# A change to a kernel

A Trainium2 kernel in raw Bass. Each change is traced through the code before it is run; then its result is given, and at the end why.

## The inputs

From the reference program:

~~~python
D_MODEL = 1024
BATCH = 1
SEQ = 256
DEPTH = 2
ATT_HEADS = 4
D_ATT = D_MODEL // 2
ATT_DV = D_ATT // ATT_HEADS
ATT_DK = ATT_DV // 2
CC_CH = D_MODEL // 4
CC_GROUPS = 4
CC_K = 31
SC_CH = D_MODEL // 4
SC_K = 3
D_MIX = D_ATT + CC_CH + SC_CH
Q_COLS = ATT_HEADS * 2 * ATT_DK
K_COLS = ATT_HEADS * 2 * ATT_DK
V_COLS = ATT_HEADS * ATT_DV
CC_COLS = 2 * CC_CH
SC_COLS = 3 * SC_CH
D_IN = Q_COLS + K_COLS + V_COLS + CC_COLS + SC_COLS
D_FF = ((8 * D_MODEL // 3 + 255) // 256) * 256
MEM_LEN = 256
XA_HEADS = 4
XA_HD = D_MODEL // XA_HEADS
Q_BLOCK = 128
EPS = 1e-6
kernel_name = "hymba_style_diffattn_conformer_shortconv_hybrid"
_drawn_inputs = setup_inputs
def setup_inputs(seed: int = 0) -> dict:
    key = jax.random.key(seed)
    ks = iter(jax.random.split(key, 40))
    def nrm(shape, scale):
        return jax.random.normal(next(ks), shape, jnp.float32) * scale
    def gain(shape):
        return 1.0 + nrm(shape, 0.02)
    L, D, F = DEPTH, D_MODEL, D_FF
    return {
        "x": nrm((BATCH, SEQ, D), 1.0),
        "mem": nrm((BATCH, MEM_LEN, D), 1.0),
        "ffn1_norm": gain((L, D)),
        "ffn1_w_gate": nrm((L, D, F), D ** -0.5),
        "ffn1_w_up": nrm((L, D, F), D ** -0.5),
        "ffn1_w_down": nrm((L, F, D), F ** -0.5),
        "mix_norm": gain((L, D)),
        "w_in": nrm((L, D, D_IN), D ** -0.5),
        "lam_q1": nrm((L, ATT_DK), 0.1),
        "lam_k1": nrm((L, ATT_DK), 0.1),
        "lam_q2": nrm((L, ATT_DK), 0.1),
        "lam_k2": nrm((L, ATT_DK), 0.1),
        "diff_subln": gain((L, ATT_DV)),
        "cc_dw": nrm((L, CC_K, CC_CH), CC_K ** -0.5),
        "cc_dw_b": nrm((L, CC_CH), 0.01),
        "cc_ln_g": gain((L, CC_CH)),
        "cc_ln_b": nrm((L, CC_CH), 0.01),
        "sc_dw": nrm((L, SC_K, SC_CH), SC_K ** -0.5),
        "w_out": nrm((L, D_MIX, D), D_MIX ** -0.5),
        "xa_norm": gain((L, D)),
        "mem_norm": gain((L, D)),
        "xa_wq": nrm((L, D, XA_HEADS * XA_HD), D ** -0.5),
        "xa_wkv": nrm((L, D, 2 * XA_HEADS * XA_HD), D ** -0.5),
        "xa_wo": nrm((L, XA_HEADS * XA_HD, D), D ** -0.5),
        "ffn2_norm": gain((L, D)),
        "ffn2_w_gate": nrm((L, D, F), D ** -0.5),
        "ffn2_w_up": nrm((L, D, F), D ** -0.5),
        "ffn2_w_down": nrm((L, F, D), F ** -0.5),
        "final_norm": gain((D,)),
    }
def setup_inputs(seed=0):
    import zlib
    import numpy as np
    out = dict(_drawn_inputs(seed))
    spreads = {}
    factors = {'ffn1_norm': 3.739,
     'lam_q1': 3.103,
     'lam_k2': 2.801,
     'diff_subln': 4.854,
     'cc_dw_b': 7.347,
     'cc_ln_g': 6.607,
     'cc_ln_b': 8.0,
     'xa_norm': 8.0,
     'mem_norm': 8.0,
     'ffn2_norm': 6.05,
     'final_norm': 2.745}
    for name, (base, spread) in spreads.items():
        noise = np.random.default_rng([zlib.crc32(name.encode()), seed]).standard_normal(out[name].shape)
        drawn = base * np.exp(spread * noise) if base else spread * noise
        out[name] = __import__('jax').numpy.asarray(drawn.astype(out[name].dtype))
    for name, factor in factors.items():
        out[name] = (out[name] * factor).astype(out[name].dtype)
    return out
~~~

## The kernel

This version passes the check below. Parts that the changes do not touch are left out, as marked.

~~~python
from contextlib import ExitStack
import concourse.bass as bass
from concourse import mybir
F32 = mybir.dt.float32
F32R = mybir.dt.float32r
BF16 = mybir.dt.bfloat16
ALU = mybir.AluOpType
ACT = mybir.ActivationFunctionType
AX_X = mybir.AxisListType.X
P = 128
EPS = 1e-6
NORMS = ("ffn1_norm", "mix_norm", "xa_norm", "ffn2_norm", "mem_norm")
D, T, L, F = 1024, 256, 2, 2816
# ... lines 14 to 16 left out
KD = D // P
TT = T // P
N = 512
CF = P
STEPS = F // CF
LAST = STEPS - 1
# ... lines 23 to 25 left out
SLOTS_H = 4
# ... lines 27 to 29 left out
FFN_BLOCKS = 3 * STEPS
MIDDLE = 11 + 8 + 4 + 4 + 4
NB = 2 * FFN_BLOCKS + MIDDLE
# ... lines 33 to 37 left out
        stage = f"ffn{f + 1}"
        for ks in head_parts(4 * l + 3 * f):
# ... lines 40 to 50 left out
    for stage, n in (("in", NIN), ("kv", NKV), ("out", NOUT), ("q", NQ), ("o", NO)):
# ... lines 52 to 55 left out
INDEX = {name: i for i, (name, width) in enumerate(RING_BLOCKS)}
def ring_places():
    place, before, at = [], [], 0
    for i, (_, w) in enumerate(RING_BLOCKS):
        at = 0 if at + w > RING else at
# ... lines 61 to 79 left out
K_ID = 0
K_MEAN = K_ID + P
K_DIST = K_MEAN + P
NCONST = K_DIST + TT * T
MASKED = 1e38
class Signals:
    def __init__(self, sem, events):
        self.sem, self.order, self.n, self.next = sem, {e: i for i, e in enumerate(events)}, len(events), 0
# ... lines 88 to 94 left out
def hymba_kernel(nc, x_d, mem_d, memT_d, w_d, par_d, const_d, fin_d, out_d):
    ctx = ExitStack()
    with ctx:
        def sb(name, shape, dt=F32):
            return ctx.enter_context(nc.sbuf_tensor(name, shape, dt))
        def sem(name):
            return ctx.enter_context(nc.semaphore(name))
# ... lines 102 to 106 left out
        x = sb("x", [P, TT, D])
        a = sb("a", [P, KD, 2, T], F32R)
        a_hi, a_lo = a[:, :, 0, :], a[:, :, 1, :]
        m_hi = sb("m_hi", [P, KD, T], F32R)
        m_lo = sb("m_lo", [P, KD, T], F32R)
        hT_hi = sb("hT_hi", [P, SLOTS_H, T], F32R)
        hT_lo = sb("hT_lo", [P, SLOTS_H, T], F32R)
        const = sb("const", [P, NCONST])
        ident = const[:, K_ID:K_ID + P]
# ... lines 116 to 121 stand in the diff
        var = sb("var", [P, TT])
        rinv = sb("rinv", [P, TT])
        ssm = sb("ssm", [P, TT])
        rmem = sb("rmem", [P, TT])
        junk = sb("junk", [P, D], BF16)
        zqk = sb("zqk", [P, 2, TT, N])
# ... lines 128 to 135 left out
        diag = scratch[:, 6 * T:7 * T]
        rinv_bc = scratch[:, 7 * T:8 * T]
        v_sb = sb("v_sb", [P, TT, N])
        u_sb = sb("u_sb", [P, TT, CC])
        gbc = sb("gbc", [P, TT, N])
# ... lines 141 to 146 left out
        acc = sb("acc", [P, 2, T])
# ... lines 148 to 155 left out
        kx = sb("kx", [P, TT, D])
        m_raw = kx[:, :, :].rearrange("p t n -> p (t n)").rearrange("p (k m) -> p k m", k=KD)
        vx = sb("vx", [P, TT, D])
        kxT = sb("kxT", [P, KD, T])
# ... lines 160 to 172 left out
        fing = gbc[:, :, :].rearrange("p t n -> p (t n)")
        y = vx
        GG = ctx.enter_context(nc.psum_tensor("G", [P, 4, N], F32))
        G = [GG[:, i, :] for i in range(4)]
        DB = [ctx.enter_context(nc.psum_tensor(f"D{i}", [P, N], F32)) for i in range(4)]
# ... lines 178 to 184 stand in the diff
        s_par = sem("params_loaded")
        s_mraw = sem("memT_loaded")
        s_out = sem("out_stored")
        w_in = [sem(f"w_loaded{i}") for i in range(LOADS)]
# ... lines 189 to 192 left out
        s_zero = sem("zeros_set")
# ... lines 194 to 201 left out
        s_rinv = sem("rinv_ready")
        s_diag = sem("diag_ready")
        s_bc = sem("rinv_in_psum")
        s_rbc = sem("rinv_broadcast")
        s_tail = sem("tail_copied")
        s_sum = sem("gate_up_summed")
        s_gu = sem("gate_up_scaled")
        s_silu = sem("silu_ready")
# ... lines 210 to 217 stand in the diff
        conv_act = signals("conv_act", ["sig", "uT", "gbc", "sT", "gbT", "std", "schi", "cchi"])
        conv_dve = signals("conv_dve", ["u", "gch", "acc", "sq", "sclo", "norm", "cclo"])
        conv_pool = signals("conv_pool", ["sc"])
        units = range(TT * HEADS)
# ... lines 222 to 239 left out
        for s_, first in ((xa_pe, "S2"), (xa_act, "pT1")):
# ... lines 241 to 243 left out
            s_.order = {e: i for i, e in enumerate(order)}
        XA_SPLITS = {4: (("o", 1), ("o", 2)), 6: (("o", 3),), 8: (("ffn2", ("gu", 0, 0, 4)),)}
# ... lines 246 to 249 left out
        def part(i):
            return slice(PLACE[i], PLACE[i] + RING_BLOCKS[i][1])
        def heads(l, stage):
            return [i for i, ((bl, bs, n), _) in enumerate(RING_BLOCKS)
                    if (bl, bs) == (l, stage) and (n in (0, 1, 2, 3) if stage in ("in", "q") else n[0] == "gu" and n[1] < 2)]
        def after_ffn(l, f):
            return heads(l, "in") if f == 0 else heads(l + 1, "ffn1") if l + 1 < L else []
# ... lines 257 to 265 stand in the diff
        def chunk(l, f, c):
            return 2 * STEPS * l + STEPS * f + c + 1
        def gain(norm, k):
            c = C_GAIN + 8 * NORMS.index(norm) + k
# ... lines 270 to 272 left out
        def tok(t):
            return slice(t * P, (t + 1) * P)
        def xT(k):
            bank, c = (G[2], DB[0], DB[2])[k // 2 if k < 4 else 2], (k - 4) // 2 if k > 5 else 0
            if k % 2:
                bank = (G[3], DB[1], DB[3])[k // 2 if k < 4 else 2]
            return bank[:, c * T:(c + 1) * T]
        def kv_banks(ch):
            return G[0:2] if ch % 2 == 0 else DB[2:4]
        block = ctx.enter_context(nc.Block())
        @block.sync
        def _(sp):
            def source(i):
# ... lines 286 to 291 left out
                base = l * NB + (0 if stage == "ffn1" else FFN_BLOCKS + MIDDLE)
# ... lines 293 to 303 left out
            def load(i):
                if BEFORE[i]:
                    sp.wait_ge(s_lo, BEFORE[i])
                src = source(i)
                n = src.shape[1]
                sp.dma_start(w_raw[:, part(i)].rearrange("p (a n) -> p a n", a=n), src).then_inc(w_in[i % LOADS], 16)
            def load_par(l):
                if l:
                    sp.wait_ge(s_alo, 32 * l)
                    sp.dma_start(par[:, 0:C_SUB], par_d[l:l + 1].rearrange("a p n -> (a p) n")[:, 0:C_SUB]
                                 ).then_inc(s_gain, 16)
                sp.dma_start(par[:, C_SUB:], par_d[l:l + 1].rearrange("a p n -> (a p) n")[:, C_SUB:]
                             ).then_inc(s_par, 16)
            for i, ((l, stage, n), _) in enumerate(RING_BLOCKS):
                load(i)
                if i in (1, 3, 5):
                    q = (i + 1) // 2
                    sp.dma_start(x[:, :, 2 * P * q:2 * P * (q + 1)],
                                 x_d[:, 2 * P * q:2 * P * (q + 1)].rearrange("(t p) n -> p t n", p=P)
                                 ).then_inc(s_x[q], 16)
                if i == 7:
                    sp.dma_start(const[:, K_MEAN:K_DIST], const_d[:, K_MEAN:K_DIST]).then_inc(s_mean, 16)
                if (l, stage, n) == (0, "ffn1", ("down", 0)):
                    load_par(0)
                if (stage, n) == ("ffn1", ("down", 4)):
                    sp.dma_start(m_raw, memT_d).then_inc(s_mraw, 16)
                if (stage, n) == ("ffn1", ("down", 5)):
                    sp.dma_start(vx[:, :, :], mem_d.rearrange("(t p) n -> p t n", p=P)).then_inc(s_mem, 16)
# ... lines 332 to 342 stand in the diff
            def rsqrt(out, mean_sq, v, n):
# ... lines 344 to 350 stand in the diff
            nc.gpsimd.memset(s_pad[:, :, :], 0.0)
            nc.gpsimd.memset(eps[:, :], EPS).then_inc(s_init, 1)
            pool.wait_ge(s_x[3], 16)
            pool.dma_start(const[:, K_DIST:], const_d[:, K_DIST:]).then_inc(s_const, 16)
            pool.drain()
            def norm(l, phase):
                pool.wait_ge(s_ssq, l * 4 + phase + 1)
                nc.gpsimd.tensor_tensor(var[:, :], ssq[:, 0, :], ssq[:, 1, :], ALU.add)
                pool.drain()
                rsqrt(rinv[:, :], var[:, :], var[:, :], TT).then_inc(s_rinv, 1)
            product = kxT[:, 0:2, :]
            def taps(out, src, weights_at, n, ks):
                table = par[:, weights_at:weights_at + 2 * n].rearrange("p (c j) -> p c j", c=2)
                for j in ks:
                    w = table[:, :, j:j + 1].to_broadcast([P, 2, T])
                    nc.gpsimd.tensor_tensor(out if j == ks[0] else product, src[:, :, j:j + T], w, ALU.mult)
                    if j != ks[0]:
                        pool.drain()
                        nc.gpsimd.tensor_tensor(out, out, product, ALU.add)
                    pool.drain()
            for l in range(L):
                norm(l, 0)
                pool.drain()
                pool.wait_ge(s_ssm, l + 1)
                rsqrt(rmem[:, :], ssm[:, :], var[:, :], TT).then_inc(s_rmem, 1)
                pool.drain()
                norm(l, 1)
                pool.wait_ge(conv_act.sem, conv_act.at(l, "gbT"))
                taps(accs[:, :, :], s_pad, C_SCW, KS, range(KS))
                nc.gpsimd.tensor_tensor(accs[:, :, :], accs[:, :, :], gbT[:, :, :], ALU.mult
                                        ).then_inc(conv_pool.sem, conv_pool.one("sc"))
                for t in range(TT):
                    pool.wait_ge(att_dve.sem, att_dve.at(l, f"sso{t}"))
                    nc.gpsimd.tensor_tensor(varo[:, t, :], sso[:, t, :], over_dv[:, 0:HEADS], ALU.mult)
                    pool.drain()
                    rsqrt(ro[:, t, :], varo[:, t, :], varo[:, t, :], HEADS
# ... lines 387 to 393 stand in the diff
            def split_block(i):
                if BEFORE[i]:
                    act.wait_ge(s_blk, BEFORE[i])
                act.wait_ge(w_in[i % LOADS], 16 * (i // LOADS + 1))
                A(w_hi[:, part(i)], w_raw[:, part(i)], ACT.Copy).then_inc(s_hi, 1)
            def split(l, stage, n):
                split_block(INDEX[l, stage, n] if stage[:3] == "ffn" else INDEX[l, stage, 0] + n)
            def a_hi_part(q, ks):
                for k in ks:
# ... lines 403 to 405 left out
                    A(a_hi[:, k, :], xT(k), ACT.Copy, scale=gain(NORMS[q % 4], k)).then_inc(s_ahi, 1)
            def squares(q, n):
                for t in range(TT):
                    act.drain()
                    if q:
                        act.wait_ge(s_xup, 4 * (q - 1) + 2 * n + t + 1)
                    elif t == 0:
                        act.wait_ge(s_x[2 * n], 16)
                        act.wait_ge(s_x[2 * n + 1], 16)
                    last = A(junk[:, 0:N], x[:, t, n * N:(n + 1) * N], ACT.Square, scale=D ** -0.5,
                             accum_out=ssq[:, n, t:t + 1])
                if n == 1:
                    last.then_inc(s_ssq, 1)
            def norm_start(q):
                squares(q, 0)
                a_hi_part(q, range(4))
                squares(q, 1)
                a_hi_part(q, range(4, 8))
            def first_norm():
                parts = head_parts(0)
                for p, ks in enumerate(parts):
                    a_hi_part(0, range(*ks))
# ... lines 428 to 442 stand in the diff
                A(tail[:, :, :], GG[:, 2 * (c % 2):2 * (c % 2) + 2, T:], ACT.Copy).then_inc(s_tail, 1)
            def silu(l, f, c):
                act.wait_ge(s_gu, chunk(l, f, c))
                A(sg[:, :], gu[:, 0, :], ACT.Silu).then_inc(s_silu, 1)
            def hidden_hi(l, f, c):
                act.wait_ge(s_h, chunk(l, f, c))
                A(hT_hi[:, c % SLOTS_H, :], hT[:, :], ACT.Copy).then_inc(s_hhi, 1)
            def broadcast(l, f):
                act.wait_ge(s_bc, 2 * l + f + 1)
                A(rinv_bc[:, :], DB[0][:, 0:T], ACT.Copy, scale=float(CC)).then_inc(s_rbc, 1)
            def memory_hi(l, k):
                act.wait_ge(s_mraw, 16 * l + 16)
                A(m_hi[:, k, :], m_raw[:, k, :], ACT.Copy, scale=gain("mem_norm", k)).then_inc(s_mhi, 1)
            def memory_squares(l, t):
                act.drain()
                act.wait_ge(s_mem, 16 * l + 16)
                last = A(junk[:, :], vx[:, t, :], ACT.Square, scale=D ** -0.5, accum_out=ssm[:, t:t + 1])
                if t == TT - 1:
                    last.then_inc(s_ssm, 1)
            def ffn(l, f):
# ... lines 463 to 465 left out
                else:
                    norm_start(4 * l + 3 * f)
                    split(l, stage, ("gu", 2, 0, 8))
                    split(l, stage, ("down", 0))
                    copy_tail(l, f, 0)
                    broadcast(l, f)
                    silu(l, f, 0)
                    hidden_hi(l, f, 0)
                for c in range(1, STEPS):
                    copy_tail(l, f, c)
# ... lines 476 to 496 stand in the diff
                    if f == 0 and 15 <= c < 17:
                        memory_squares(l, c - 15)
            def mixer(l):
                norm_start(4 * l + 1)
                split(l, "in", 4)
                act.wait_ge(s_rinv, l * 4 + 2)
                act.wait_ge(s_blk, INDEX[l, "in", 0] + 4)
                for t in range(TT):
                    last = A(sig[:, t, :], G[t][:, CC:2 * CC], ACT.Sigmoid, scale=rinv[:, t:t + 1])
# ... lines 506 to 508 left out
                A(u_pad[:, :, KC - 1:], DB[0][:, :].rearrange("p (c t) -> p c t", c=2), ACT.Copy
# ... lines 510 to 512 left out
                for t in range(TT):
                    last = A(gbc[:, t, :], G[2 + t][:, :], ACT.Copy, scale=rinv[:, t:t + 1])
# ... lines 515 to 518 left out
                A(s_pad[:, :, KS - 1:], DB[1][:, :].rearrange("p (c t) -> p c t", c=2), ACT.Copy
# ... lines 520 to 542 left out
                A(elam[:, :], lam2[:, :], ACT.Exp).then_inc(att_act.sem, att_act.one("elam"))
                act.wait_ge(s_rmem, l + 1)
                def exp(u):
                    W = P * (u // HEADS + 1)
                    act.wait_ge(att_dve.sem, att_dve.at(l, f"max{u}"))
                    for c in range(2):
                        last = A(e_sb[:, u % 2, c, 0:W], s_sb[:, c, 0:W], ACT.Exp, scale=SCALE,
                                 bias=nmx[:, u % 2, c:c + 1], accum_out=den[:, u % 2, c:c + 1])
# ... lines 551 to 558 left out
                for u in units:
                    split(l, "kv", u + 2)
                    if u == 5:
                        act.wait_ge(conv_pe.sem, conv_pe.at(l, "var"))
                        A(std[:, :], DB[3][:, 0:T], ACT.Sqrt, bias=eps[:, 0:1]).then_inc(conv_act.sem, conv_act.one("std"))
                    if u + 1 < len(units):
                        exp(u + 1)
                    if u == 5:
                        act.wait_ge(conv_pool.sem, conv_pool.at(l, "sc"))
                        A(a_hi[:, A_SC:A_SC + 2, :], accs[:, :, :], ACT.Copy).then_inc(conv_act.sem, conv_act.one("schi"))
                    if u == 7:
                        act.wait_ge(conv_dve.sem, conv_dve.at(l, "norm"))
                        for c in range(2):
                            A(sq[:, c, :], acc[:, c, :], ACT.Silu, scale=col(C_LNG + c), bias=col(C_LNB + c))
                        act.drain()
                        A(a_hi[:, A_CC:A_CC + 2, :], sq[:, :, :], ACT.Copy).then_inc(conv_act.sem, conv_act.one("cchi"))
# ... lines 575 to 594 left out
                def o_hi(t):
                    act.wait_ge(att_pe.sem, att_pe.at(l, f"oT{t}"))
                    A(a_hi[:, A_ATT:, tok(t)], G[2 + t][:, :].rearrange("p (h t) -> p h t", h=HEADS), ACT.Copy,
                      scale=gsub[:, 0:1]).then_inc(att_act.sem, att_act.one(f"oT{t}"))
# ... lines 599 to 608 left out
            def cross(l):
                norm_start(4 * l + 2)
                split(l, "q", 4)
                act.wait_ge(s_rinv, l * 4 + 3)
                def hq_copy(ch):
                    act.wait_ge(s_blk, INDEX[l, "q", 0] + 2 * ch + 4)
                    for t in range(TT):
                        last = A(hq[:, t, ch * N:(ch + 1) * N], G[2 * ch + t][:, :], ACT.Copy,
                                 scale=rinv[:, t:t + 1])
# ... lines 618 to 624 left out
                def exp(u):
                    act.wait_ge(xa_dve.sem, xa_dve.at(l, f"max{u}"))
                    A(e_x[:, u % 2, :], G[0][:, 0:T], ACT.Exp, scale=XSCALE, bias=nmx[:, u % 2, 0:1],
                      accum_out=den[:, u % 2, 0:1]).then_inc(xa_act.sem, xa_act.one(f"exp{u}"))
                def oT_hi(u):
                    h, t = u // 2, u % 2
                    act.wait_ge(xa_pe.sem, xa_pe.at(l, f"oT{u}"))
                    A(a_hi[:, 2 * h:2 * h + 2, tok(t)], G[3][:, 0:T].rearrange("p (k t) -> p k t", k=2),
                      ACT.Copy).then_inc(xa_act.sem, xa_act.one(f"oT{u}"))
# ... lines 634 to 661 left out
                for i in heads(l, "ffn2")[1:]:
                    split_block(i)
# ... lines 664 to 666 left out
            A(junk[:, 0:8], eps[:, :], ACT.Silu)
            for l in range(L):
                act.wait_ge(s_gain, 16 * l + 16)
                ffn(l, 0)
                act.wait_ge(s_par, 16 * l + 16)
# ... lines 672 to 684 stand in the diff
            def split_block(i):
                dve.wait_ge(s_hi, i)
                V.tensor_tensor(w_lo[:, part(i)], w_raw[:, part(i)], w_hi[:, part(i)].bitcast(F32), ALU.subtract
                                ).then_inc(s_lo, 1)
            def split(l, stage, n):
                split_block(INDEX[l, stage, n] if stage[:3] == "ffn" else INDEX[l, stage, 0] + n)
            def a_lo_part(q, ks):
                for k in ks:
                    dve.wait_ge(s_ahi, 8 * q + k + 1)
                    V.scalar_tensor_tensor(a_lo[:, k, :], xT(k), gain(NORMS[q % 4], k),
                                           a_hi[:, k, :].bitcast(F32), ALU.mult, ALU.subtract).then_inc(s_alo, 1)
            def x_update(n, factor):
                for t in range(TT):
                    xs = x[:, t, n * N:(n + 1) * N]
                    V.scalar_tensor_tensor(xs, DB[2 * n + t][:, :], factor, xs, ALU.mult, ALU.add
                                           ).then_inc(s_xup, 1)
            def first_half(q):
                dve.wait_ge(s_half, q + 1)
                x_update(0, FACTORS[q % 4])
            def second_half(q):
                dve.wait_ge(s_blk, last_of(q // 4, LAST_STAGES[q % 4]) + 1)
                x_update(1, FACTORS[q % 4])
            def norm_lo(q):
                a_lo_part(q, range(0, 2))
                second_half(q - 1)
                a_lo_part(q, range(2, 8))
            def first_norm():
                dve.wait_ge(w_in[0], 16)
                V.tensor_copy(w_hi[:, part(0)], w_raw[:, part(0)])
                dve.drain()
                V.tensor_tensor(w_lo[:, part(0)], w_raw[:, part(0)], w_hi[:, part(0)].bitcast(F32), ALU.subtract
                                ).then_inc(s_lo, 1)
                dve.wait_ge(s_gain, 16)
                parts = head_parts(0)
                for p, ks in enumerate(parts):
                    a_lo_part(0, range(*ks))
# ... lines 721 to 734 stand in the diff
                for t in range(TT):
                    last = V.tensor_scalar(diag[:, tok(t)], ident, rinv[:, t:t + 1], None, ALU.mult)
                last.then_inc(s_diag, 1)
            def pair_sum(l, f, c):
                dve.wait_ge(s_tail, chunk(l, f, c))
                V.tensor_tensor(gu[:, :, :], GG[:, 2 * (c % 2):2 * (c % 2) + 2, 0:T], tail[:, :, :], ALU.add
                                ).then_inc(s_sum, 1)
            def pair_scale(l, f, c):
                if c == 0:
                    dve.wait_ge(s_rbc, 2 * l + f + 1)
                dve.drain()
                V.tensor_tensor(gu[:, :, :], gu[:, :, :],
                                rinv_bc[:, :].rearrange("p (b t) -> p b t", b=1).to_broadcast([P, 2, T]), ALU.mult
                                ).then_inc(s_gu, 1)
            def hidden(l, f, c):
                dve.wait_ge(s_silu, chunk(l, f, c))
                V.tensor_tensor(hT[:, :], gu[:, 1, :], sg[:, :], ALU.mult).then_inc(s_h, 1)
            def hidden_lo(l, f, c):
                dve.wait_ge(s_hhi, chunk(l, f, c))
                V.tensor_tensor(hT_lo[:, c % SLOTS_H, :], hT[:, :], hT_hi[:, c % SLOTS_H, :].bitcast(F32),
                                ALU.subtract).then_inc(s_hlo, 1)
            def memory_lo(l, k):
                dve.wait_ge(s_mhi, KD * l + k + 1)
                V.scalar_tensor_tensor(m_lo[:, k, :], m_raw[:, k, :], gain("mem_norm", k),
                                       m_hi[:, k, :].bitcast(F32), ALU.mult, ALU.subtract).then_inc(s_mlo, 1)
            def ffn(l, f):
# ... lines 761 to 763 left out
                else:
                    norm_lo(4 * l + 3 * f)
                    rinv_diag(l, f)
                    split(l, stage, ("gu", 2, 0, 8))
                    split(l, stage, ("down", 0))
# ... lines 769 to 771 left out
                    hidden_lo(l, f, 0)
                for c in range(1, STEPS):
                    pair_sum(l, f, c)
                    pair_scale(l, f, c)
# ... lines 776 to 798 stand in the diff
                dve.wait_ge(s_par, 16 * l + 16)
                for i in range(2):
                    q, k = C_LAM + 2 * i * DK, C_LAM + (2 * i + 1) * DK
                    last = V.scalar_tensor_tensor(lamj[:, i, :], par[:, q:q + DK], 1.0, par[:, k:k + DK],
                                                  ALU.mult, ALU.mult, accum_out=lam2[:, i:i + 1])
                last.then_inc(att_dve.sem, att_dve.one("lam2"))
                V.tensor_scalar(gsub[:, :], col(C_SUB), col(C_REST), None, ALU.mult)
                dve.wait_ge(s_rinv, l * 4 + 2)
                dve.wait_ge(conv_act.sem, conv_act.at(l, "sig"))
                for t in range(TT):
                    last = V.scalar_tensor_tensor(u_sb[:, t, :], G[t][:, 0:CC], rinv[:, t:t + 1], sig[:, t, :],
                                                  ALU.mult, ALU.mult)
                last.then_inc(conv_dve.sem, conv_dve.one("u"))
                split(l, "in", 5)
                def taps(ks):
                    for j in ks:
                        for c in range(2):
                            w = col(C_CCW + c * KC + j)
                            src = u_pad[:, c, j:j + T]
                            if j == 0:
                                last = V.tensor_scalar(acc[:, c, :], src, w, col(C_CCB + c), ALU.mult, ALU.add)
                            else:
                                last = V.scalar_tensor_tensor(acc[:, c, :], src, w, acc[:, c, :], ALU.mult, ALU.add)
                        dve.drain()
# ... lines 823 to 841 left out
                def scores(u):
# ... lines 843 to 853 left out
                    dve.drain()
                    V.reduce_max(mx[:, :], s_sb[:, :, 0:W], AX_X)
                    dve.drain()
                    V.tensor_scalar(nmx[:, u % 2, :], mx[:, :], -SCALE, None, ALU.mult
                                    ).then_inc(att_dve.sem, att_dve.one(f"max{u}"))
                def combine(u):
# ... lines 860 to 862 left out
                    dve.drain()
                    V.tensor_scalar(rden[:, 1:2], rden[:, 1:2], lam[:, 0:1], None, ALU.mult)
                    dve.drain()
                    V.tensor_scalar(e_sb[:, u % 2, 1, 0:W], e_sb[:, u % 2, 1, 0:W], rden[:, 1:2], None, ALU.mult)
                    dve.drain()
# ... lines 868 to 888 left out
                for u in units:
# ... lines 890 to 894 left out
                    if u == 3:
                        last.then_inc(conv_dve.sem, conv_dve.one("acc"))
                    if u == 4:
# ... lines 898 to 900 left out
                        dve.drain()
# ... lines 902 to 912 left out
                    if u == 6:
                        dve.wait_ge(conv_act.sem, conv_act.at(l, "std"))
                        V.reciprocal(std[:, :], std[:, :])
                        dve.drain()
                        for c in range(2):
                            last = V.tensor_tensor(acc[:, c, :], acc[:, c, :], std[:, :], ALU.mult)
                        last.then_inc(conv_dve.sem, conv_dve.one("norm"))
# ... lines 920 to 939 left out
            def cross(l):
# ... lines 941 to 944 left out
                def row_max(u):
                    dve.wait_ge(xa_pe.sem, xa_pe.at(l, f"S{u}"))
                    V.reduce_max(mx[:, u % 2:u % 2 + 1], G[0][:, 0:T], AX_X)
                    dve.drain()
                    V.tensor_scalar(nmx[:, u % 2, 0:1], mx[:, u % 2:u % 2 + 1], -XSCALE, None, ALU.mult
                                    ).then_inc(xa_dve.sem, xa_dve.one(f"max{u}"))
                def oT_lo(u):
                    h, t = u // 2, u % 2
                    dve.wait_ge(xa_act.sem, xa_act.at(l, f"oT{u}"))
                    V.tensor_tensor(a_lo[:, 2 * h:2 * h + 2, tok(t)],
                                    G[3][:, 0:T].rearrange("p (k t) -> p k t", k=2),
                                    a_hi[:, 2 * h:2 * h + 2, tok(t)].bitcast(F32), ALU.subtract
                                    ).then_inc(xa_dve.sem, xa_dve.one(f"oT{u}"))
                row_max(0)
                for u in range(10):
                    if u < 8:
                        dve.wait_ge(xa_act.sem, xa_act.at(l, f"exp{u}"))
                        V.reciprocal(rden[:, u % 4:u % 4 + 1], den[:, u % 2, 0:1]
# ... lines 963 to 968 left out
                        split(l, stage, n)
                for i in heads(l, "ffn2")[1:3]:
                    split_block(i)
# ... lines 972 to 994 stand in the diff
            TR = nc.tensor.transpose
            def weights(i):
                pe.wait_ge(s_lo, i + 1)
                return w_hi[:, part(i)], w_lo[:, part(i)]
            def product(out, hi, lo, whi, wlo, start, stop):
                M(out, hi, whi, start=start, stop=False)
                M(out, hi, wlo, start=False, stop=False)
                return M(out, lo, whi, start=False, stop=stop)
            def wide(l, stage, i, ahi, alo, banks, ks, cols=N, ready=None, between=None):
                whi, wlo = weights(INDEX[l, stage, i])
                for n, k in enumerate(ks):
# ... lines 1006 to 1009 left out
                    for t in range(TT):
                        last = product(banks[t][:, 0:cols], ahi[:, k, tok(t)], alo[:, k, tok(t)],
                                       whi[:, n * cols:(n + 1) * cols], wlo[:, n * cols:(n + 1) * cols],
                                       k == 0, k == KD - 1)
                last.then_inc(s_blk, 1)
            def down(l, stage, i, hi, lo, ks, start, between=None):
                whi, wlo = weights(INDEX[l, stage, i])
                for n, k in enumerate(ks):
                    if n == 1 and between is not None:
                        between()
                    for c in range(2):
                        w = slice(n * D + c * N, n * D + (c + 1) * N)
                        for t in range(TT):
                            last = product(DB[2 * c + t][:, :], hi[:, k, tok(t)], lo[:, k, tok(t)], whi[:, w],
                                           wlo[:, w], start and n == 0, False)
                last.then_inc(s_blk, 1)
            def last_down(q, hi, lo, ks):
                whi, wlo = weights(last_of(q // 4, LAST_STAGES[q % 4]))
                for c in range(2):
# ... lines 1029 to 1035 stand in the diff
                                           wlo[:, w], False, n == 1)
                    if c == 0:
                        last.then_inc(s_half, 1)
                last.then_inc(s_blk, 1)
            def x_transposes(q, ks):
                if q == 0:
                    pe.wait_ge(s_x[ks[0] // 2], 16)
                for k in ks:
                    for t in range(TT):
                        last = TR(xT(k)[:, tok(t)], x[:, t, k * P:(k + 1) * P], ident)
                    if k < 4 or q == 0:
                        last.then_inc(s_xT, 1)
                if ks[-1] == 7 and q:
# ... lines 1049 to 1057 left out
            def gate_up(l, f, c, ks, ready=None):
                for (bl, stage, n), _ in RING_BLOCKS:
                    if (bl, stage) == (l, f"ffn{f + 1}") and n[0:2] == ("gu", c) and n[2] <= ks[0] < n[3]:
                        k0, k1 = n[2:4]
                        whi, wlo = weights(INDEX[bl, stage, n])
                for k in ks:
                    if ready is not None:
                        pe.wait_ge(s_alo, ready + k + 1)
                    at = 2 * (k - k0) * P
                    gate, up = slice(at, at + P), slice(at + P, at + 2 * P)
                    both = a[:, k, :, :].rearrange("p a t -> p (a t)")
                    M(G[2 * (c % 2)], whi[:, gate], both, start=k == 0, stop=False)
                    M(G[2 * (c % 2) + 1], whi[:, up], both, start=k == 0, stop=False)
                    M(G[2 * (c % 2)][:, T:], wlo[:, gate], a[:, k, 0, :], start=False, stop=k == KD - 1)
                    last = M(G[2 * (c % 2) + 1][:, T:], wlo[:, up], a[:, k, 0, :], start=False, stop=k == KD - 1)
                    if k == k1 - 1:
                        last.then_inc(s_blk, 1)
            def transpose_pairs(src, banks, signals_, names):
                for b, bank in enumerate(banks):
                    for i in range(2):
                        for t in range(TT):
                            last = TR(bank[:, i * T + t * P:i * T + (t + 1) * P], src(t, 2 * b + i), ident)
                    if names[b]:
                        last.then_inc(signals_.sem, signals_.one(names[b]))
            def ffn(l, f):
                stage, q = f"ffn{f + 1}", 4 * l + 3 * f
                for k in range(0, KD, 2):
                    if k == 2 and q:
                        second_transposes(q)
                    gate_up(l, f, 0, range(k, k + 2), ready=8 * q)
# ... lines 1088 to 1100 stand in the diff
                    hidden_ready(c)
# ... lines 1102 to 1120 stand in the diff
                pe.wait_ge(conv_dve.sem, conv_dve.at(l, "u"))
                transpose_pairs(lambda t, i: u_sb[:, t, i * P:(i + 1) * P], [DB[0]], conv_pe, ["uT"])
                wide(l, "in", 5, a_hi, a_lo, G[2:4], range(4, 8))
                wide(l, "in", 6, a_hi, a_lo, G[0:2], range(8), cols=CC)
# ... lines 1125 to 1127 left out
                transpose_pairs(lambda t, i: gch[:, t, i * P:(i + 1) * P], [DB[1]], conv_pe, ["sT"])
                transpose_pairs(lambda t, i: gbc[:, t, i * P:(i + 1) * P], [DB[2]], conv_pe, ["gbT"])
# ... lines 1130 to 1132 left out
                transpose_pairs(lambda t, i: zqk[:, 0, t, i * P:(i + 1) * P], [DB[3], DB[0]], att_pe, ["qT0", "qT1"])
# ... lines 1134 to 1137 left out
                transpose_pairs(lambda t, i: zqk[:, 1, t, i * P:(i + 1) * P], [DB[1], DB[2]], att_pe, ["kT0", "kT1"])
# ... lines 1139 to 1164 left out
                pe.wait_ge(s_mlo, KD * (l + 1))
                def moment(event, src, bank):
                    if event == "mean":
                        pe.wait_ge(att_act.sem, att_act.at(l, "kv1"))
                    pe.wait_ge(conv_dve.sem, conv_dve.at(l, {"mean": "acc", "var": "sq"}[event]))
# ... lines 1170 to 1214 left out
            def cross(l):
# ... lines 1216 to 1258 left out
                for u in range(10):
# ... lines 1260 to 1269 left out
                    if u in XA_BLOCKS:
                        b = XA_BLOCKS[u]
                        pe.wait_ge(xa_dve.sem, xa_dve.at(l, f"oT{2 * b + 1}"))
                        down(l, "o", b, a_hi, a_lo, (2 * b, 2 * b + 1), b == 0,
                             between=(lambda: oT(7)) if b == 2 else None)
                pe.wait_ge(xa_dve.sem, xa_dve.at(l, "oT7"))
                last_down(4 * l + 2, a_hi, a_lo, (6, 7))
            def warm(n):
                for _ in range(n):
# ... lines 1279 to 1285 stand in the diff
                ffn(l, 0)
                mixer(l)
                cross(l)
                ffn(l, 1)
def kernel(**inputs):
# ... lines 1291 to 1297 left out
    stream = np.zeros((L * NB + AHEAD, P, BLOCK), np.float32)
    at = 0
# ... lines 1300 to 1304 left out
    def put_wide(w):
        put(w[:D // 2])
        put(w[D // 2:])
    for l in range(L):
        def ffn(n):
            gate, up, down = (a[f"ffn{n}_w_{k}"][l] for k in ("gate", "up", "down"))
# ... lines 1311 to 1354 left out
    const = np.zeros((P, NCONST), np.float32)
# ... lines 1356 to 1375 left out
~~~

## The check

Each version is built for the chip and then run in the instruction-level simulator with its race detector on. The run must end, and the outputs must be finite and agree with the reference within bounds. A version can fail by a data race, a semaphore race, a deadlock, NaN or inf, wrong values, a read of memory that it has not written, or a refusal by the build. The simulator fills memory that was never written with NaN and refuses most reads of bytes that still belong to an earlier tile. The race detector takes semaphore waits and drains, with what follows from them, as order. Queue order serves between TensorE's matmuls and transposes, except in the row-tile case below; on another engine it does not order a compute instruction's write after an earlier compute instruction's read, whatever the distance. It also counts as data races, when nothing orders them, two engines on one PSUM bank and 32-partition quadrant, reads included; two matmuls from different row tiles of one tiling mode into one bank and quadrant; and two Pool instructions in which different Q7 cores both read or both write the same 16 partitions, the cores being counted from each operand's start partition. A wait on an engine's compute instruction covers its earlier compute instructions. Most reads of SBUF or PSUM bytes last written under another tensor's name are refused, padding included.

## Change 1, to the kernel above

~~~diff
--- before.py
+++ after.py
@@ -116,6 +116,9 @@
         mean_w = const[:, K_MEAN:K_MEAN + P]
         par = sb("par", [P, NPAR])
         half = sb("half", [P, 8])
+        ssf = sb("ssf", [P, 4])
+        fbias = sb("fbias", [P, 2])
+        froot = sb("froot", [P, 2])
         over_dv = sb("over_dv", [P, 8])
         eps = sb("eps", [P, 8])
         ssq = sb("ssq", [P, 2, TT])
@@ -178,7 +181,7 @@
         s_x = [sem(f"x_loaded{i}") for i in range(4)]
         s_gain = sem("gains_loaded")
         s_mean = sem("mean_weights_loaded")
-        s_id = sem("identity_loaded")
+        s_id = sem("identity_made")
         s_const = sem("const_loaded")
         s_mem = sem("mem_loaded")
         s_fing = sem("final_gain_loaded")
@@ -210,8 +213,14 @@
         s_h = sem("h_ready")
         s_hhi = sem("hT_hi_ready")
         s_hlo = sem("hT_lo_ready")
+        s_piece = sem("last_piece_summed")
+        s_end = sem("last_x_updated")
+        s_sqr = sem("last_squares_ready")
+        s_bias = sem("last_bias_ready")
+        s_root = sem("last_root_ready")
+        s_recip = sem("last_rinv_ready")
         s_gained = sem("x_times_final_gain")
-        s_fin = [sem("final_ready0"), sem("final_ready1")]
+        s_fin = [sem(f"final_ready{i}") for i in range(4)]
         s_mhi = sem("mem_hi_ready")
         s_mlo = sem("mem_lo_ready")
         conv_pe = signals("conv_pe", ["uT", "sT", "gbT", "mean", "var"])
@@ -257,9 +266,9 @@
         def last_of(l, stage):
             n = {"ffn1": ("last",), "ffn2": ("last",), "out": NOUT - 1, "o": NO - 1}[stage]
             return INDEX[l, stage, n]
-        STAGES = ("ffn1", "in", "q", "ffn2")
         LAST_STAGES = ("ffn1", "out", "o", "ffn2")
         FACTORS = (0.5, 1.0, 1.0, 0.5)
+        ENDS = ((0, 0, N), (0, N, D), (1, 0, N), (1, N, D))
         def gu_end(l, f, c):
             ks = head_parts(4 * l + 3 * f)[-1] if c < 2 else (4, 8) if (l, f, c) == (0, 0, 2) else (0, 8)
             return INDEX[l, f"ffn{f + 1}", ("gu", c) + ks] + 1
@@ -332,11 +341,10 @@
                 if (stage, n) == ("ffn2", ("down", 4)) and l + 1 < L:
                     load_par(l + 1)
             sp.dma_start(fing, fin_d).then_inc(s_fing, 16)
-            for n in range(2):
-                for t in reversed(range(TT)):
-                    w = slice(n * N, (n + 1) * N)
-                    sp.wait_ge(s_fin[t], n + 1)
-                    sp.dma_start(out_d[tok(t), w], y[:, t, w]).then_inc(s_out, 16)
+            for t, n in ((0, 0), (0, 1), (1, 1)):
+                w = slice(n * N, (n + 1) * N)
+                sp.wait_ge(s_fin[2 * t + n], 1)
+                sp.dma_start(out_d[tok(t), w], y[:, t, w]).then_inc(s_out, 16)
             sp.wait_ge(s_out, 2 * 16 * TT)
         @block.gpsimd
         def _(pool):
@@ -344,7 +352,10 @@
                 nc.gpsimd.tensor_tensor(v, mean_sq, eps[:, 0:n], ALU.add)
                 pool.drain()
                 return nc.gpsimd.tensor_tensor(out, v, half[:, 0:n], ALU.pow)
-            pool.dma_start(const[:, 0:P], const_d[:, 0:P]).then_inc(s_id, 16)
+            nc.gpsimd.memset(ident, 1.0)
+            pool.drain()
+            nc.gpsimd.affine_select(ident, ident, [[-1, P]], ALU.is_equal, 0.0, base=0, channel_multiplier=1
+                                    ).then_inc(s_id, 1)
             nc.gpsimd.memset(half[:, :], -0.5)
             nc.gpsimd.memset(over_dv[:, :], 1.0 / DV)
             nc.gpsimd.memset(u_pad[:, :, :], 0.0)
@@ -387,7 +398,9 @@
                           ).then_inc(att_pool.sem, att_pool.one(f"ro{t}"))
                 norm(l, 2)
                 norm(l, 3)
-            norm(L, 0)
+            pool.wait_ge(s_fing, 16)
+            pool.wait_ge(s_end, 3)
+            nc.gpsimd.tensor_tensor(y[:, 1, 0:N], x[:, 1, 0:N], fing[:, 0:N], ALU.mult).then_inc(s_gained, 1)
         @block.scalar
         def _(act):
             A = nc.scalar.activation
@@ -428,15 +441,14 @@
                     split(0, "ffn1", ("gu", 1) + ks)
                     if p < 3:
                         split(0, "ffn1", ("gu", 0) + parts[p + 1])
-                    if p == 1:
-                        squares(0, 0)
+                    if p in (1, 2):
+                        squares(0, p - 1)
                 split(0, "ffn1", ("gu", 2, 0, 4))
                 copy_tail(0, 0, 0)
-                squares(0, 1)
                 split(0, "ffn1", ("gu", 2, 4, 8))
                 broadcast(0, 0)
+                split(0, "ffn1", ("down", 0))
                 silu(0, 0, 0)
-                split(0, "ffn1", ("down", 0))
                 hidden_hi(0, 0, 0)
             def copy_tail(l, f, c):
                 act.wait_ge(s_blk, gu_end(l, f, c))
@@ -476,21 +488,19 @@
                     if c + 2 < STEPS:
                         split(l, stage, ("gu", c + 2, 0, 8))
                     if c == STEPS - 2:
-                        split(l, stage, ("down", c - 1))
+                        split(l, stage, ("last",))
                     nexts = after_ffn(l, f) if c == LAST else []
                     for i in nexts[0:1]:
                         split_block(i)
                     silu(l, f, c)
-                    for i in nexts[1:2]:
-                        split_block(i)
                     if c < STEPS - 4:
                         split(l, stage, ("down", c))
                     if c == STEPS - 3:
                         split(l, stage, ("down", c - 1))
-                    if c == STEPS - 2:
-                        split(l, stage, ("last",))
                     hidden_hi(l, f, c)
-                    for i in nexts[2:]:
+                    if c == STEPS - 3:
+                        split(l, stage, ("down", c))
+                    for i in nexts[1:]:
                         split_block(i)
                     if f == 0 and 7 <= c < 15:
                         memory_hi(l, c - 7)
@@ -672,13 +682,21 @@
                 mixer(l)
                 cross(l)
                 ffn(l, 1)
-            squares(4 * L, 0)
-            squares(4 * L, 1)
+            A(junk[:, 0:8], eps[:, :], ACT.Sqrt)
+            for p, (t, lo, hi) in enumerate(ENDS):
+                act.drain()
+                act.wait_ge(s_end, p + 1)
+                A(junk[:, lo:hi], x[:, t, lo:hi], ACT.Square, scale=D ** -0.5, accum_out=ssf[:, p:p + 1]
+                  ).then_inc(s_sqr, 1)
+                if p in (1, 3):
+                    act.drain()
+                    act.wait_ge(s_bias, t + 1)
+                    A(froot[:, t:t + 1], ssf[:, p:p + 1], ACT.Sqrt, bias=fbias[:, t:t + 1]).then_inc(s_root, 1)
+            act.wait_ge(s_recip, 2)
             act.wait_ge(s_gained, 1)
-            act.wait_ge(s_rinv, 4 * L + 1)
-            for n in range(2):
-                w = slice(n * N, (n + 1) * N)
-                A(y[:, 0, w], y[:, 0, w], ACT.Copy, scale=rinv[:, 0:1]).then_inc(s_fin[0], 1)
+            A(y[:, 1, 0:N], y[:, 1, 0:N], ACT.Copy, scale=rinv[:, 1:2]).then_inc(s_fin[2], 1)
+            act.wait_ge(s_fin[2], 1)
+            act.dma_start(out_d[tok(1), 0:N], y[:, 1, 0:N]).then_inc(s_out, 16)
         @block.vector
         def _(dve):
             V = nc.vector
@@ -721,14 +739,14 @@
                     split(0, "ffn1", ("gu", 1) + ks)
                     if p < 3:
                         split(0, "ffn1", ("gu", 0) + parts[p + 1])
+                dve.wait_ge(s_id, 1)
+                rinv_diag(0, 0)
                 split(0, "ffn1", ("gu", 2, 0, 4))
                 pair_sum(0, 0, 0)
-                dve.wait_ge(s_id, 16)
-                rinv_diag(0, 0)
                 split(0, "ffn1", ("gu", 2, 4, 8))
                 pair_scale(0, 0, 0)
+                split(0, "ffn1", ("down", 0))
                 hidden(0, 0, 0)
-                split(0, "ffn1", ("down", 0))
                 hidden_lo(0, 0, 0)
             def rinv_diag(l, f):
                 dve.wait_ge(s_rinv, 4 * l + 3 * f + 1)
@@ -776,23 +794,23 @@
                     if c + 2 < STEPS:
                         split(l, stage, ("gu", c + 2, 0, 8))
                     if c == STEPS - 2:
-                        split(l, stage, ("down", c - 1))
+                        split(l, stage, ("last",))
                     nexts = after_ffn(l, f) if c == LAST else []
                     hidden(l, f, c)
-                    for i in nexts[0:2]:
-                        split_block(i)
                     if c < STEPS - 4:
                         split(l, stage, ("down", c))
                     if c == STEPS - 3:
                         split(l, stage, ("down", c - 1))
-                    if c == STEPS - 2:
-                        split(l, stage, ("last",))
                     hidden_lo(l, f, c)
-                    for i in nexts[2:]:
+                    if c == STEPS - 3:
+                        split(l, stage, ("down", c))
+                    for i in nexts[0:3]:
                         split_block(i)
                     if f == 0 and 7 <= c < 15:
                         memory_lo(l, c - 7)
-                first_half(4 * l + 3 * f)
+                if after_ffn(l, f):
+                    first_half(4 * l + 3 * f)
+                    split_block(after_ffn(l, f)[3])
             def mixer(l):
                 norm_lo(4 * l + 1)
                 split(l, "in", 4)
@@ -972,23 +990,49 @@
                 first_half(4 * l + 2)
                 split_block(heads(l, "ffn2")[3])
             lamj = v_sb[:, 0, 0:2 * DK].rearrange("p (a k) -> p a k", a=2)
-            V.memset(acc[:, :, :], 0.0).then_inc(s_zero, 1)
+            V.memset(acc[:, 0, 0:P], 0.0)
+            V.memset(acc[:, 1, :], 0.0).then_inc(s_zero, 1)
             dve.wait_ge(s_init, 1)
             for l in range(L):
                 ffn(l, 0)
                 mixer(l)
                 cross(l)
                 ffn(l, 1)
-            second_half(4 * L - 1)
+            def update(p):
+                t, lo, hi = ENDS[p]
+                n = lo // N
+                dve.wait_ge(s_piece, p + 1)
+                V.scalar_tensor_tensor(x[:, t, lo:hi], DB[2 * n + t][:, lo - n * N:hi - n * N], 0.5, x[:, t, lo:hi],
+                                       ALU.mult, ALU.add).then_inc(s_end, 1)
+            def gained(t, n):
+                w = slice(n * N, (n + 1) * N)
+                V.tensor_tensor(y[:, t, w], x[:, t, w], fing[:, w], ALU.mult)
+            def scaled(t, n):
+                w = slice(n * N, (n + 1) * N)
+                V.tensor_scalar(y[:, t, w], y[:, t, w], rinv[:, t:t + 1], None, ALU.mult).then_inc(s_fin[2 * t + n], 1)
+            def inverse(t):
+                dve.wait_ge(s_root, t + 1)
+                V.reciprocal(rinv[:, t:t + 1], froot[:, t:t + 1]).then_inc(s_recip, 1)
+                dve.drain()
             dve.wait_ge(s_fing, 16)
+            update(0)
             dve.drain()
-            for t in range(TT):
-                V.tensor_tensor(y[:, t, :], x[:, t, :], fing, ALU.mult).then_inc(s_gained, 1)
+            gained(0, 0)
+            dve.wait_ge(s_sqr, 1)
+            V.tensor_scalar(fbias[:, 0:1], ssf[:, 0:1], EPS, None, ALU.add).then_inc(s_bias, 1)
+            update(1)
             dve.drain()
-            dve.wait_ge(s_rinv, 4 * L + 1)
-            for n in range(2):
-                w = slice(n * N, (n + 1) * N)
-                V.tensor_scalar(y[:, 1, w], y[:, 1, w], rinv[:, 1:2], None, ALU.mult).then_inc(s_fin[1], 1)
+            gained(0, 1)
+            update(2)
+            inverse(0)
+            scaled(0, 0)
+            update(3)
+            dve.wait_ge(s_sqr, 3)
+            V.tensor_scalar(fbias[:, 1:2], ssf[:, 2:3], EPS, None, ALU.add).then_inc(s_bias, 1)
+            gained(1, 1)
+            inverse(1)
+            scaled(1, 1)
+            scaled(0, 1)
         @block.tensor
         def _(pe):
             M = nc.tensor.matmul
@@ -1029,7 +1073,7 @@
                     for n, k in enumerate(ks):
                         w = slice(n * D + c * N, n * D + (c + 1) * N)
                         for t in range(TT):
-                            if (c, n, t) == (1, 1, 1) and q < 4 * L - 1:
+                            if (c, n, t) == (1, 1, 1):
                                 pe.wait_ge(s_xup, 4 * q + 2)
                                 x_transposes(q + 1, range(4))
                             last = product(DB[2 * c + t][:, :], hi[:, k, tok(t)], lo[:, k, tok(t)], whi[:, w],
@@ -1088,13 +1132,12 @@
                     if q == 0 and k + 2 < KD:
                         x_transposes(q, range(k + 2, k + 4))
                     gate_up(l, f, 1, range(k, k + 2))
-                def broadcast():
-                    pe.wait_ge(s_diag, 2 * l + f + 1)
-                    for t in range(TT):
-                        last = M(DB[0][:, tok(t)], mean_w, diag[:, tok(t)], start=True, stop=True)
-                    last.then_inc(s_bc, 1)
-                if q:
-                    broadcast()
+                if q == 0:
+                    pe.wait_ge(s_mean, 16)
+                pe.wait_ge(s_diag, 2 * l + f + 1)
+                for t in range(TT):
+                    last = M(DB[0][:, tok(t)], mean_w, diag[:, tok(t)], start=True, stop=True)
+                last.then_inc(s_bc, 1)
                 def hidden_ready(c):
                     pe.wait_ge(s_hlo, chunk(l, f, c))
                 def down_chunk(c):
@@ -1102,19 +1145,25 @@
                     down(l, stage, ("down", c), hT_hi, hT_lo, (c % SLOTS_H,), c == 0)
                 for c in range(2, STEPS):
                     pe.wait_ge(s_sum, chunk(l, f, c - 2))
-                    if (q, c) == (0, 2):
-                        gate_up(l, f, c, range(0, 4))
-                        pe.wait_ge(s_mean, 16)
-                        broadcast()
-                        gate_up(l, f, c, range(4, 8))
-                    else:
-                        gate_up(l, f, c, range(KD))
+                    for ks in ((0, 4), (4, 8)) if (q, c) == (0, 2) else ((0, 8),):
+                        gate_up(l, f, c, range(*ks))
                     if c < STEPS - 2:
                         down_chunk(c - 2)
                 down_chunk(STEPS - 4)
                 down_chunk(STEPS - 3)
                 hidden_ready(LAST)
-                last_down(q, hT_hi, hT_lo, ((STEPS - 2) % SLOTS_H, LAST % SLOTS_H))
+                ks = ((STEPS - 2) % SLOTS_H, LAST % SLOTS_H)
+                if q < 4 * L - 1:
+                    last_down(q, hT_hi, hT_lo, ks)
+                    return
+                whi, wlo = weights(last_of(l, stage))
+                for t, at, end in ENDS:
+                    c = at // N
+                    for n, k in enumerate(ks):
+                        w = slice(n * D + at, n * D + end)
+                        last = product(DB[2 * c + t][:, at - c * N:end - c * N], hT_hi[:, k, tok(t)], hT_lo[:, k, tok(t)],
+                                       whi[:, w], wlo[:, w], False, n == 1)
+                    last.then_inc(s_piece, 1)
             def mixer(l):
                 first_blocks(l, "in", 4 * l + 1)
                 wide(l, "in", 4, a_hi, a_lo, G[2:4], range(4))
@@ -1279,7 +1328,7 @@
                     M(DB[3][:, 0:T], acc[:, 0, 0:P], acc[:, 1, :], start=True, stop=True)
             pe.wait_ge(s_zero, 1)
             warm(4)
-            pe.wait_ge(s_id, 16)
+            pe.wait_ge(s_id, 1)
             x_transposes(0, range(2))
             warm(1)
             for l in range(L):
~~~

### Trace

1. The hunks in order.
- New SBUF `ssf` [P,4], `fbias` [P,2], `froot` [P,2]; 32 bytes per partition.
- `s_id` renamed; six new semaphores; `s_fin` grows from two to four.
- `STAGES` goes; `ENDS` lists (t, lo, hi): (0,0,512), (0,512,1024), (1,0,512), (1,512,1024).
- Sync stores three quarters of `y`; ACT stores the fourth.
- Pool builds `ident` by memset and `affine_select`; `norm(L, 0)` becomes one multiply into `y[:, 1, 0:N]`.
- ACT `first_norm`: squares at p = 1 and 2; `("down", 0)` split before `silu`.
- ACT and DVE `ffn`: splits of down 19, `last` and `nexts` move.
- ACT tail: squares into `ssf`, Sqrt into `froot`, a scale and a DMA.
- DVE `first_norm`: `rinv_diag` moves up. `acc` memset is narrowed. New DVE tail.
- PE: the broadcast is unconditional before c=2; q=7 ends in four pieces.

2. Does `ident` come out right and ordered? The memset writes ones, `pool.drain()` follows, and `affine_select` keeps elements where p - j == 0 and fills 0.0. Its increment makes `s_id` 1. PE waits for 1 before the transposes and DVE before `rinv_diag(0, 0)`. The loads of `K_MEAN` and `K_DIST` touch other columns. Closed.

3. Are all bytes of the warm-up written? `warm` reads `acc[:, 0, 0:P]` and `acc[:, 1, :]`. Both memsets write exactly those, and the wait on the second covers the first. `acc[:, 0, P:T]` is first written by tap j == 0. Closed.

4. Can the first norm stall? ACT at p=2 waits for `s_x[2]` and `s_x[3]`; the latter load is issued after block 5, and needs nothing from ACT beyond the blocks split by then. `s_ssq` reaches 1, Pool gives `s_rinv` 1, and DVE has finished its head splits before `rinv_diag`. PE waits for `s_mean` 16 (issued after block 7) and `s_diag` 1. No cycle appears.

5. Does the earlier broadcast overwrite live PSUM? `DB[0][:, 0:T]` held `xT(2)`. Each `gate_up(…, ready=0)` waits `s_alo` up to k+1 = 8, so the ACT and DVE reads of all transposes are over. The next writer, `down` chunk 0, waits `s_hlo` 1, which follows `pair_scale`, `s_rbc` and the ACT read. That closes the bank question.

6. Do the splits stay in ring order, as `dve.wait_ge(s_hi, i)` requires? STEPS is 22. Before: c=17 gives gu 19, down 17; c=18 gu 20; c=19 gu 21, down 18; c=20 down 19, last. After: c=19 gives gu 21, down 18, down 19; c=20 gives last. The sequence is the same on ACT and DVE. `nexts` stays 0,1,2,3, with DVE doing number 3 after `first_half`.

7. Does an earlier split wait on PE work that needs it? Splitting `last` before `silu(20)` may wait for blocks up to down 19. PE needs `s_sum` 19 and `s_hlo` 19 for those, and both are issued already by c=20. At LAST, ACT splits only `nexts[0]` before `silu`, as before. DVE reaches `hidden_lo(21)` before any `nexts`, which lengthens no dependency. No deadlock.

8. The last PE piece loop, by hand: p=0 writes `DB[0]`, p=1 `DB[2]`, p=2 `DB[1]`, p=3 `DB[3]`, each over n=0,1 with `start` False and stop at n=1. `w` is n*1024+at to n*1024+end, the same columns as `last_down`. DVE reads `DB[2 * n + t]` after `s_piece` p+1, while PE is in another bank. `first_half` is skipped because `after_ffn(1, 1)` is empty. The values match the former sum.

9. ACT tail. p=0: `s_end` 1, `ssf[0]`, `s_sqr` 1. p=1: `s_end` 2, `ssf[1]`, drain, `s_bias` 1, `froot[0]` = sqrt(ssf1 + ssf0 + EPS). p=2: `s_end` 3, `ssf[2]`, `s_sqr` 3. p=3: `s_end` 4, then `froot[1]` with `s_bias` 2. The drains order `junk` and `ssf`. The arithmetic and the reciprocals are right, and the waits find their increments.

10. Outputs. `s_fin` 0, 1 and 3 come from DVE, `s_fin[2]` from ACT; Pool's write of `y[:, 1, 0:N]` waits `s_end` 3 and `s_fing`, and ACT waits `s_gained` 1. `s_out` collects 4 × 16 = 64, equal to `2 * 16 * TT`. Sound.

11. DVE tail, read after write. `update(0)`, `dve.drain()`, `gained(0, 0)`: ordered. `update(1)`, `dve.drain()`, `gained(0, 1)`: ordered. `update(2)`'s result is read by Pool and ACT behind `s_end` 3. `rinv` is read after the drain in `inverse`. The `y` quarters have a drain before `scaled`.

12. What orders `update(3)` before `gained(1, 1)`? The lines are `update(3)`, `dve.wait_ge(s_sqr, 3)`, the `fbias[:, 1:2]` write, `gained(1, 1)`. `update(3)` writes `x[:, 1, 512:1024]` and raises `s_end` to 4. `gained(1, 1)` reads those same bytes. Could the `s_sqr` wait cover it? `s_sqr` 3 is raised by ACT at p=2, which waited only for `s_end` 3, the increment of `update(2)`. Nothing waits for `s_end` 4 on the way; only `s_sqr` 4 would follow from it. The drain in `inverse(0)` lies before the write, that of `inverse(1)` after the read.

13. Could the queue serve? The Trainium skill's VectorE page says the per-op pipeline flush does not make a same-engine read after write safe, although it measured one intervening op as enough to remove the staleness. One small op does stand between here. The check, however, takes waits and drains as order and grants queue order to TensorE. The surrounding code drains at such a place even with a split between, as in `pair_sum`, split, `pair_scale`.

14. Weighing: the ring order, PSUM use, counts and values all hold. The one gap is the DVE pair on `x[:, 1, 512:1024]`, present on every schedule. The forecast is a data race there; the remaining doubt is whether the detector lets the intervening instruction count.

Verdict before the run: it fails with a data race (chance of passing: 20 in 100).

### Result

The version failed with a data race.

~~~text
RaceCondition: Single-core race (core 0)
READ(x) without proper synchronization with prior op WRITE(x) which is DVE instruction #1119, but this READ is only synchronized with DVE instructions through #1117.
Prior Instruction I-4839 : DVE TensorScalarPtr wait:S[last_piece_summed]>=4 out=[dt.float32@x_set+1536:[[2048, 128], [1, 512]]] in=[dt.float32@D3_set:[[512, 128], [1, 512]], 0.5, dt.float32@x_set+1536:[[2048, 128], [1, 512]]] op0=AluOpType.mult reverse0=False op1=AluOpType.add reverse1=False apply_transpose=False is_tensor_scalar_addr=False is_scalar_tensor_tensor=True is_tensor_tensor_scan=False negate_second_output=False  update:S[last_x_updated]++1
Current Instruction I-4842 : DVE TensorTensor out=[dt.float32@vx_set+1536:[[2048, 128], [1, 512]]] in=[dt.float32@x_set+1536:[[2048, 128], [1, 512]], dt.float32@gbc_set+512:[[1024, 128], [1, 512]]] op=AluOpType.mult 
~~~

## Trying a fix

Step 12 found it. WRITE(x), DVE #1119, is `update(3)` with its wait for 4 and `x_set+1536`; the read, I-4842, is `gained(1, 1)`, synchronized only through #1117. It needs a drain after `update(3)`, as after `update(0)` and `update(1)`; no other printed tail pair lacks one.

~~~diff
--- before.py
+++ after.py
@@ -1028,4 +1028,5 @@
             scaled(0, 0)
             update(3)
+            dve.drain()
             dve.wait_ge(s_sqr, 3)
             V.tensor_scalar(fbias[:, 1:2], ssf[:, 2:3], EPS, None, ALU.add).then_inc(s_bias, 1)
~~~

The drain lies between the write of `x[:, 1, 512:1024]` and its read in `gained(1, 1)`, so the pair is ordered. It changes no semaphore count and waits only for DVE work whose `s_piece` increments PE raises unaided, so it adds no cycle. Later reads of `y` and `rinv` have the drain in `inverse(1)`. What remains is a fault beyond this point, in the final scales or stores, or wrong values that the race hid. Chance of passing: 91 in 100.

The patched version passed the check.

The pass confirms that the added `dve.drain()` cures the race and that no other fault shows in the simulator; the patched version was not run on a chip. Nothing of change 1 is undone. A drain directly before `gained(1, 1)` would order the pair as well.

## Why change 1 failed

The rule comes from the check's text: between two DVE instructions only waits and drains, with what follows from them, are order. The kernel before change 1 had `dve.drain()` between `second_half(4 * L - 1)` and the multiply by `fing`. The new tail kept that cover for its first two pieces only on DVE, and lost it for the fourth.

For the chip the case is unclear. The Trainium skill's VectorE page says a same-engine read after write is not safe by itself, but its measurements found that one intervening DVE op removed the stale read, and the `fbias` op intervenes. A chip run of this pair: not run.

The trace in hindsight. The forecast was right. Step 12 decided it, and named the pair that the message reports.

Step 7 is false in "PE needs `s_sum` 19 and `s_hlo` 19 for those": `chunk(l, f, c)` adds 1, so in the first feed-forward pass gate and up 21 wait for `s_sum` 20, and down 19 for `s_hlo` 20. Both are issued before `silu(20)`, so its conclusion stands. Its "may wait for blocks up to down 19" rests on left-out ring lines.

The result settles the doubt in steps 13 and 14: the intervening `fbias` instruction does not count as order for the detector. The patched version's pass bears out, in the simulator, the conclusions of steps 2 to 11 on deadlock, PSUM and values.

To carry over. When a kernel tail is cut into pieces with interleaved updates, check for each piece that a drain or a wait lies between its own write and its same-engine read, and which exact increment that wait's count goes back to.
